# A change to a kernel

A Trainium2 kernel in raw Bass. Each change is traced through the code before it is run; then its result is given, and at the end why.

## The inputs

From the reference program:

~~~python
D_MODEL = 1024
BATCH = 1
SEQ = 256
DEPTH = 2
DEC_BATCH = 8
DEC_SEQ = 8
PAST_LEN = 2048
PAGE_SIZE = 128
HEAD_DIM = 64
N_HEADS = 8
N_KV_HEADS = 2
GROUP = N_HEADS // N_KV_HEADS
ATTN_DIM = N_HEADS * HEAD_DIM
KV_DIM = N_KV_HEADS * HEAD_DIM
WINDOW = 128
ATTN_SCALE = HEAD_DIM ** -0.5
CONV_DIM = 256
CONV_WIDTH = 3
N_MEM = 256
MEM_HEADS = 4
MEM_DIM = MEM_HEADS * HEAD_DIM
N_BRANCH = 3
IN_DIM = ATTN_DIM + 2 * KV_DIM + 3 * CONV_DIM + MEM_DIM + N_BRANCH * D_MODEL
D_FF = 2816
N_EXPERTS = 8
TOP_K = 2
N_DENSE = (DEPTH + 1) // 2
N_MOE = DEPTH // 2
ALPHA = (2 * DEPTH) ** 0.25
BETA = (8 * DEPTH) ** -0.25
LN_EPS = 1e-5
kernel_name = "hybrid_swa_sink_shortconv_memxattn_moe_deepnorm_step"
~~~

The reference program's inputs, by name, type and shape:

~~~text
x_prompt: float32 [1, 256, 1024]
x_sample: float32 [8, 8, 1024]
mem_prompt: float32 [1, 256, 1024]
cache_win_k: float32 [2, 8, 128, 2, 64]
cache_win_v: float32 [2, 8, 128, 2, 64]
cache_conv: float32 [2, 8, 2, 256]
cache_mem_k: float32 [2, 8, 256, 4, 64]
cache_mem_v: float32 [2, 8, 256, 4, 64]
w_in: float32 [2, 1024, 4864]
conv_w: float32 [2, 3, 256]
sink: float32 [2, 8]
p_attn: float32 [2, 512, 1024]
p_conv: float32 [2, 256, 1024]
p_mem: float32 [2, 256, 1024]
w_o: float32 [2, 1024, 1024]
w_mem_k: float32 [2, 1024, 256]
w_mem_v: float32 [2, 1024, 256]
ln1_g: float32 [2, 1024]
ln1_b: float32 [2, 1024]
ln2_g: float32 [2, 1024]
ln2_b: float32 [2, 1024]
ffn_w_gate: float32 [1, 1024, 2816]
ffn_w_up: float32 [1, 1024, 2816]
ffn_w_down: float32 [1, 2816, 1024]
router_w: float32 [1, 1024, 8]
router_b: float32 [1, 8]
exp_w_gate: float32 [1, 8, 1024, 2816]
exp_w_up: float32 [1, 8, 1024, 2816]
exp_w_down: float32 [1, 8, 2816, 1024]
~~~

## The kernel

This version passes the check below. Parts that the changes do not touch are left out, as marked.

~~~python
from contextlib import ExitStack
import concourse.bass as bass
from concourse import mybir
F32 = mybir.dt.float32
F32R = mybir.dt.float32r
BF16 = mybir.dt.bfloat16
I32 = mybir.dt.int32
U32 = mybir.dt.uint32
ALU = mybir.AluOpType
ACT = mybir.ActivationFunctionType
AX = mybir.AxisListType.X
P = 128
# ... lines 13 to 18 left out
T = NP + NS
HD = 64
NEG = -1.0e30
# ... lines 22 to 26 left out
NE = 8
ROUNDS = 3
PAIRS = NE // 2
UNIT = 2048
RING = 6
HI_RING = 3
HALVES = (slice(0, UNIT // 2), slice(UNIT // 2, UNIT))
RING_MOE = 11
AHEAD = HI_RING - 1
# ... lines 36 to 49 left out
STREAM = layer_units(0)[:1] + MEM_UNITS + layer_units(0)[1:] + ffn_units() + layer_units(1)
N_DENSE = len(STREAM)
UNIT_OF = {u: n for n, u in enumerate(STREAM)}
# ... lines 53 to 67 left out
NX = len(EXPERT)
NPAIR = 2 * NX
# ... lines 70 to 80 left out
GATHER_AFTER = {28: 0, 29: 1, 30: 2, 31: 3}
SCATTER_AFTER = {n: n for n in range(6)}
# ... lines 83 to 87 left out
ONE_HOT_AT = 14
# ... lines 89 to 109 left out
    after = {0: [], 1: [("event", "memk", 0, 0)], 3: []}
# ... lines 111 to 120 left out
        after[w].sort(key=lambda x: 3 if x[0] == "event" and x[1] != "probs" else order[x[0]])
# ... lines 122 to 146 left out
def build_trunk(nc, A, O):
    with ExitStack() as ctx:
# ... lines 149 to 177 left out
        mask_dec = take("mask_dec", [P, 2, 192])
# ... lines 179 to 182 left out
        small = take("small", [P, 64])
# ... lines 184 to 186 left out
        iota_i = at("iota_i", [P, P], I32, place["at"] - 4 * T)
# ... lines 188 to 190 left out
        iota_f = take("iota_f", [P, P])
        row_i = take("row_i", [P, 4], I32)
        row_f = take("row_f", [P, 4])
# ... lines 194 to 262 left out
        total_i = take("total_i", [P, 1], I32)
# ... lines 264 to 270 left out
        cnt = take("cnt", [P, 4])
# ... lines 272 to 295 left out
        ld = [sem(f"loaded{s}") for s in range(RING_MOE)]
        hi_done = sem("hi_done")
        lo_done = sem("lo_done")
        unit_done = sem("unit_done")
# ... lines 300 to 307 left out
        const = sem("const")
# ... lines 309 to 362 left out
        rt_total = sem("rt_total")
# ... lines 364 to 368 left out
        scat_mm = sem("scat_mm")
        scat_cp = sem("scat_cp")
# ... lines 371 to 374 left out
        xe_lo = sem("xe_lo")
        e_silu = sem("e_silu")
        e_h = sem("e_h")
        e_tr = sem("e_tr")
        e_hi = sem("e_hi")
        e_lo = sem("e_lo")
        y_hi = sem("y_hi")
        y_lo = sem("y_lo")
# ... lines 383 to 405 left out
        def wait_out(eng, l, tile):
            unit, last, mids = OUT_SIGNAL[tile]
            if last:
                eng.wait_ge(unit_done, UNIT_OF[layer_units(l)[unit]] + 1)
            else:
                eng.wait_ge(out_mm, l * OUT_MIDS + mids)
        def attention_out(j):
# ... lines 413 to 422 left out
            if kind == "smem":
                for a in range(2):
                    for p in range(2):
                        h = slice(64 * a, 64 * a + 64)
# ... lines 427 to 431 left out
            for kv in range(2):
                h = slice(64 * kv, 64 * kv + 64)
# ... lines 434 to 459 left out
        def _(sp):
            for t in range(2):
                sp.dma_start(xstage[:, t, :], A["x_prompt"][0, 128 * t:128 * t + 128, :]).then_inc(ld_x[t], 16)
            sp.dma_start(xstage[0:64, 2, :], A["x_sample"].rearrange("b t d -> (b t) d")).then_inc(ld_x[2], 16)
            for h in range(2):
                ks = slice(4 * h, 4 * h + 4)
                sp.dma_start(tiled(raw[0], 256)[:, ks], unit_source(STREAM[0])[:, ks]).then_inc(ld_first[h], 16)
            for n, u in enumerate(STREAM):
                if n == 0:
                    continue
                if n == 1:
                    for t in range(2):
                        sp.dma_start(mstage[:, t, :], A["mem_prompt"][0, 128 * t:128 * t + 128, :]).then_inc(ld_mem, 16)
                s = n % RING
                if n >= RING:
                    sp.wait_ge(unit_done, n - RING + 1)
                if u[0] == "pattn":
                    rows = A["p_attn"][u[1]].rearrange("(a g d) n -> a d g n", a=2, g=4)
                    for a in range(2):
                        sp.dma_start(tiled(raw[s], 512)[64 * a:64 * a + 64],
                                     rows[a, :, :, 512 * u[2]:512 * u[2] + 512]).then_inc(ld[s], 16)
                else:
# ... lines 482 to 488 stand in the diff
                if unit[0] == "d":
                    i = unit[1]
                    src = A["exp_w_down"][0][expert(e), 256 * i:256 * i + 256, :]
                    sp.dma_start(tiled(raw_moe[s], D), src.rearrange("o (k p) n -> p (o k) n", p=P)).then_inc(ld[s], 16)
                    return
# ... lines 494 to 502 stand in the diff
            sp.wait_ge(tr_mm, 2 * N_EVENTS)
            for m in range(2):
# ... lines 505 to 517 stand in the diff
                sp.wait_ge(fin_cp, t + 1)
                dst = (O["y_prompt"][0, t0:t0 + tn, :] if t < 2
                       else O["y_sample"].rearrange("b t d -> (b t) d"))
                sp.dma_start(dst, yout[0:tn, t, :]).then_inc(dma_y, 16)
            sp.wait_ge(dma_y, 16 * 3)
        @block.gpsimd
        def _(pool):
            steps = [0]
            def link(ins):
                steps[0] += 1
                ins.then_inc(pchain, 1)
                pool.wait_ge(pchain, steps[0])
            link(pool.memset(ident[:, :], 0.0))
            pool.affine_select(out=ident[:, :], in_=ident[:, :], compare_op=ALU.not_equal, fill=1.0,
                               base=0, pattern=[[-1, P]], channel_multiplier=1).then_inc(const, 1)
            pool.memset(mean_of[:, :], 1.0 / D).then_inc(const, 1)
            link(pool.memset(mask_win[:, :], 0.0))
            pool.affine_select(out=mask_win[:, 0:128], in_=mask_win[:, 0:128], compare_op=ALU.is_gt,
                               fill=NEG, base=0, pattern=[[1, P]], channel_multiplier=-1).then_inc(const, 1)
            pool.affine_select(out=mask_win[:, 128:256], in_=mask_win[:, 128:256], compare_op=ALU.is_ge,
                               fill=NEG, base=0, pattern=[[-1, P]], channel_multiplier=1).then_inc(const, 1)
            pool.memset(eps[:, :], EPS).then_inc(const, 1)
            pool.iota(row_i[:, 0:1], pattern=[[0, 1]], base=0, channel_multiplier=1).then_inc(const, 1)
            pool.iota(iota_i[:, :], pattern=[[1, P]], base=0, channel_multiplier=0).then_inc(const, 1)
# ... lines 542 to 555 left out
            pool.wait_ge(ld[UNIT_OF[MEM_UNITS[-1]]], 16)
# ... lines 557 to 572 left out
            for l in range(2):
                e0, j0 = l * N_EVENTS, l * NJ
                if l == 1:
                    pool.wait_ge(unit_done, UNIT_OF[("fd", 0, NBLK - 1)] + 1)
# ... lines 577 to 608 left out
            pool.wait_ge(unit_done, N_DENSE)
# ... lines 610 to 614 left out
            pool.memset(ygl[:, :, :].bitcast(F32), 0.0).then_inc(y_lo, 1)
            pool.affine_select(out=rank_of[:, :], in_=ones[:, :], compare_op=ALU.is_gt, fill=0.0,
                               base=0, pattern=[[1, P]], channel_multiplier=-1).then_inc(const, 1)
            pool.affine_select(out=rank_sam[:, :], in_=ones[0:64, :], compare_op=ALU.is_gt, fill=0.0,
                               base=0, pattern=[[0, 2], [1, 64]], channel_multiplier=-1).then_inc(const, 1)
            pool.wait_ge(dma_mid, 16 * (8 + 20 * 2))
            pool.wait_ge(dma_out, 16 * 4)
        CONSTS = 7
        CONST_LOADS = 18 * 16
        @block.scalar
        def _(act):
            def hi(n):
# ... lines 627 to 630 left out
                if n >= HI_RING:
                    act.wait_ge(unit_done, n - HI_RING + 1)
                act.activation(high[n % HI_RING][:, :], raw[n % RING][:, :], ACT.Copy).then_inc(hi_done, 1)
            def hi_moe(step, m):
                s = (m + MOE_FIRST) % RING_MOE
                act.wait_ge(ld[s], step * LDX_STEP + (LD_BASE[s] + 16 * (m // RING_MOE + 1)))
                act.wait_ge(unit_done, step * NPAIR + (N_DENSE + m - HI_RING + 1))
                act.activation(high[(N_DENSE + m) % HI_RING][:, :], raw_moe[s][:, :], ACT.Copy).then_inc(hi_done, 1)
# ... lines 639 to 650 left out
            act.wait_ge(const, CONSTS)
# ... lines 652 to 786 left out
            for i in range(NBLK):
                for half in range(2):
                    hi(UNIT_OF[("fg" if half == 0 else "fu", 0, i)] + AHEAD)
# ... lines 790 to 792 left out
                    if half == 1:
                        act.wait_ge(unit_done, UNIT_OF[("fg", 0, i)] + 1)
# ... lines 795 to 799 left out
            for i in range(NBLK):
                hi(UNIT_OF[("fd", 0, i)] + AHEAD)
# ... lines 802 to 804 left out
            def xtok_hi(k):
                t, half = k % 3, slice(512 * (k // 3), 512 * (k // 3) + 512)
# ... lines 807 to 811 left out
            def gathered(first, c, bank=7):
                act.wait_ge(gath_mm, first + (c + 1))
# ... lines 814 to 827 left out
            def residual(k):
                half = slice(512 * (k // 3), 512 * (k // 3) + 512)
# ... lines 830 to 833 left out
            gathered(0, 0, FIRST_BANK[0])
            for k in range(3, 6):
                residual(k)
# ... lines 837 to 862 stand in the diff
                act.activation(yout[:, t, :], acc[:, t, :], ACT.Copy, accum_out=stat[:, t, 0:1]).then_inc(sum_done, 1)
            def deviation(t):
                act.wait_ge(mean_done, t + 1)
# ... lines 866 to 876 left out
        def _(dve):
            links = [0]
            def link(ins):
                links[0] += 1
                ins.then_inc(chain, 1)
                dve.wait_ge(chain, links[0])
            def lo_moe(step, m):
                s = (m + MOE_FIRST) % RING_MOE
                dve.wait_ge(hi_done, step * NPAIR + (N_DENSE + m + 1))
                dve.tensor_tensor(low_moe[s][:, :], raw_moe[s][:, :],
                                  high[(N_DENSE + m) % HI_RING][:, :].bitcast(F32), ALU.subtract).then_inc(lo_done, 1)
            def lo(n):
                if n >= N_DENSE:
                    lo_moe(0, n - N_DENSE)
                    return
                dve.wait_ge(hi_done, n + 1)
                dve.tensor_tensor(low[n % RING][:, :], raw[n % RING][:, :],
                                  high[n % HI_RING][:, :].bitcast(F32), ALU.subtract).then_inc(lo_done, 1)
# ... lines 895 to 902 left out
            for h, (before_it, done) in enumerate(((first_hi, first_lo), (hi_done, lo_done))):
                for k in range(3 * h, 3 * h + 3):
                    start_part(k)
                dve.wait_ge(before_it, 1)
# ... lines 907 to 917 stand in the diff
                dve.wait_ge(start_tr, len(START) + 1)
# ... lines 919 to 937 stand in the diff
                dve.wait_ge(sc_mm, l * NJ + j + 1)
                if kind in ("smem", "pmem"):
                    if l * NJ + j >= 1:
                        dve.wait_ge(exp_done, l * NJ + j)
                    link(dve.tensor_reduce(small[:, 0:n], ps_sc[:, 0:n, 0:w], AX, ALU.max))
                    dve.tensor_scalar(small[:, 8:8 + n], small[:, 0:n], -SCALE, None, ALU.mult).then_inc(sc_cp, 1)
# ... lines 944 to 947 left out
                nmax, shift = small[:, 8:8 + n], small[:, 12:12 + n]
                if l == 0 and JOBS[j] == ("pwin", (0, 0)):
                    dve.wait_ge(ld_const, CONST_LOADS)
                    link(dve.tensor_scalar(sink_p[:, :, :], sink_p[:, :, :], -1.0, None, ALU.mult))
                    link(dve.tensor_scalar(sink_s[:, :, :], sink_s[:, :, :], -1.0, None, ALU.mult))
                if kind == "pwin":
                    mask = mask_win[:, 256 - w:256].unsqueeze(1).to_broadcast([P, n, w])
                    nsink = sink_p[:, l, 4 * idx[1]:4 * idx[1] + 4]
                    link(dve.scalar_tensor_tensor(sc[:, 0:n, 0:w], ps_sc[:, 0:n, 0:w], SCALE, mask, ALU.mult, ALU.add))
                else:
                    nsink = sink_s[:, l, :].unsqueeze(2).to_broadcast([P, 2, 2])
                    for kv in range(2):
                        link(dve.scalar_tensor_tensor(sc[:, 2 * kv:2 * kv + 2, 0:w], ps_sc[:, 2 * kv:2 * kv + 2, 0:w],
                                                      SCALE, mask_dec[:, :, :], ALU.mult, ALU.add))
                link(dve.tensor_reduce(small[:, 0:n], sc[:, 0:n, 0:w], AX, ALU.max))
                link(dve.tensor_scalar(small[:, 4:4 + n], small[:, 0:n], -1.0, None, ALU.mult))
                if kind == "swin":
                    v = lambda c: small[:, c:c + 4].rearrange("p (a b) -> p a b", b=2)
                    link(dve.tensor_tensor(v(8), v(4), nsink, ALU.min))
                    dve.tensor_tensor(v(12), v(8), nsink, ALU.subtract).then_inc(sc_cp, 1)
                else:
                    link(dve.tensor_tensor(nmax, small[:, 4:8], nsink, ALU.min))
                    dve.tensor_tensor(shift, nmax, nsink, ALU.subtract).then_inc(sc_cp, 1)
            def normalise(l, j):
# ... lines 972 to 974 left out
                den = small[:, 16:16 + n]
                if kind in ("pwin", "swin"):
                    link(dve.tensor_tensor(den, den, small[:, 24:28], ALU.add))
                link(dve.reciprocal(small[:, 20:20 + n], den))
                dve.tensor_tensor(sc[:, 0:n, 0:w], sc[:, 0:n, 0:w],
                                  small[:, 20:20 + n].unsqueeze(2).to_broadcast([P, n, w]), ALU.mult).then_inc(probs, 1)
# ... lines 981 to 985 left out
            def conv(l):
                dve.wait_ge(z_cp, l * 38 + 14)
                dve.wait_ge(tr_cp, l * N_EVENTS + EVENT_NO[("kvtok", 0, 0)] + 1)
                dve.wait_ge(const, CONSTS)
# ... lines 990 to 992 left out
                link(dve.tensor_tensor(uext[:, :, 2:NP + 2], c_gate[:, :, 0:NP], h[:, :, 0:NP], ALU.mult))
                for f in range(2):
                    link(dve.tensor_tensor(smp(2)[:, f], bt(c_gate)[:, f], bt(h)[:, f], ALU.mult))
                for f in range(2):
                    w = lambda j: vecs[:, 64 + 6 * l + 2 * j + f:65 + 6 * l + 2 * j + f]
                    for out, u in ((c_gate[:, f, 0:NP], lambda s: uext[:, f, s:s + NP]),
                                   (bt(c_gate)[:, f], lambda s: smp(s)[:, f])):
                        link(dve.tensor_scalar(out, u(0), w(0), None, ALU.mult))
                        link(dve.scalar_tensor_tensor(out, u(1), w(1), out, ALU.mult, ALU.add))
                        link(dve.scalar_tensor_tensor(out, u(2), w(2), out, ALU.mult, ALU.add))
                dve.tensor_tensor(c_gate[:, :, :], c_gate[:, :, :], b_gate, ALU.mult).then_inc(conv_done, 1)
# ... lines 1004 to 1008 left out
            def merge(l, kind, f):
                n = l * len(OUTS) + OUT_NO[(kind, f)]
                wait_out(dve, l, (kind, f))
                if kind == "pconv":
                    dve.scalar_tensor_tensor(merged[:, f, :], gate[:, f, :], 1.0, ps[:, n % 3, 0:T],
                                             ALU.add, ALU.mult).then_inc(merge_done, 1)
                else:
                    link(dve.scalar_tensor_tensor(gate[:, f, :], gate[:, f, :], 1.0, ps[:, n % 3, 0:T], ALU.add, ALU.mult))
                    dve.tensor_tensor(merged[:, f, :], merged[:, f, :], gate[:, f, :], ALU.add).then_inc(merge_done, 1)
            def merged_lo(l, f):
                dve.wait_ge(mh_done, KD * l + f + 1)
                dve.scalar_tensor_tensor(xl[:, f, :], merged[:, f, :], 0.5, xh[:, f, :].bitcast(F32),
                                         ALU.mult, ALU.subtract).then_inc(ml_done, 1)
            def residual(l, f):
                n = l * len(OUTS) + OUT_NO[("wo", f)]
                wait_out(dve, l, ("wo", f))
                dve.scalar_tensor_tensor(x[:, f, :], x[:, f, :], ALPHA, ps[:, n % 3, 0:T],
                                         ALU.mult, ALU.add).then_inc(resid, 1)
            def layer_norm(L, vec):
# ... lines 1028 to 1034 left out
                for f in range(KD + 1):
                    if f < KD:
                        dve.tensor_tensor(sq[:, f, :], x[:, f, :], std[:, :], ALU.mult).then_inc(normed, 1)
# ... lines 1038 to 1042 left out
                    if vec is not None and f < KD:
                        dve.wait_ge(normed, KD * L + f + 1)
                        dve.tensor_scalar(x[:, f, :], sq[:, f, :], vecs[:, vec + f:vec + f + 1],
                                          vecs[:, vec + 16 + f:vec + 17 + f], ALU.mult, ALU.add).then_inc(x_new, 1)
            def mixer(l):
                pending = None
                for i, u in enumerate(layer_units(l)):
                    if u[0] == "pattn":
                        for f in range(4 * u[2], 4 * u[2] + 4):
                            merge(l, "pattn", f)
                            if f == 1:
                                lo(UNIT_OF[u] + AHEAD)
                            if f % 4 >= 1:
                                merged_lo(l, f - 1)
                        merged_lo(l, 4 * u[2] + 3)
                        if u[2] == 1:
                            lo(UNIT_OF[u] + AHEAD)
                        continue
# ... lines 1061 to 1069 stand in the diff
                        dve.wait_ge(och_done, l + 1)
                        dve.tensor_tensor(ocl[:, :, :], hbc[:, 4:6, :], och[:, :, :].bitcast(F32), ALU.subtract).then_inc(ocl_done, 1)
                        dve.wait_ge(ocl_done, l + 1)
                    if u == ("z", l, 6):
# ... lines 1074 to 1092 left out
            for i in range(NBLK):
                lo(UNIT_OF[("fg", 0, i)] + AHEAD)
                if i >= 1:
                    ffn_low(i - 1)
                lo(UNIT_OF[("fu", 0, i)] + AHEAD)
                dve.wait_ge(ff_silu, i + 1)
                dve.wait_ge(unit_done, UNIT_OF[("fu", 0, i)] + 1)
                if i >= 2:
                    dve.wait_ge(ff_lo, i - 1)
                dve.tensor_tensor(hfull[:, i % 2, :, :], silu[:, i % 2, :, :],
                                  ps[:, 4 * (i % 2) + 2:4 * (i % 2) + 4, 0:T], ALU.mult).then_inc(ff_h, 1)
            ffn_low(NBLK - 1)
            for i in range(NBLK):
                lo(UNIT_OF[("fd", 0, i)] + AHEAD)
            for k, f in enumerate((4, 5, 6, 7, 0, 1, 2, 3)):
                if k < KD - 1:
                    dve.wait_ge(down_mm, k + 1)
                else:
                    dve.wait_ge(unit_done, UNIT_OF[("fd", 0, NBLK - 1)] + 1)
                dve.scalar_tensor_tensor(x[:, f, :], x[:, f, :], ALPHA, ps[:, f, 0:T], ALU.mult, ALU.add).then_inc(resid, 1)
# ... lines 1113 to 1118 left out
            def xtok_lo(k):
                t, half = k % 3, slice(512 * (k // 3), 512 * (k // 3) + 512)
# ... lines 1121 to 1137 left out
            experts = iota_f[:, 0:NE].unsqueeze(1).to_broadcast([P, 3, NE])
# ... lines 1139 to 1141 left out
            link(dve.tensor_tensor(chosen[:, :, :], oh1[:, :, :], oh2[:, :, :], ALU.add))
# ... lines 1143 to 1146 left out
            link(dve.scalar_tensor_tensor(posm[:, :, :], chosen[:, :, :], -65536.0, ranks, ALU.mult, ALU.add))
            for k in range(ROUNDS):
                last = dve.tensor_scalar(pos[:, :, NE * k:NE * k + NE], posm[:, :, :], 65536.0 - 128.0 * k, None, ALU.add)
            link(last)
            def one_hot(step):
                dve.tensor_copy(pcur[:, :, :], pos[:, :, bass.ds(step * 2, 2)]).then_inc(pc_done, 1)
                dve.wait_ge(pc_done, step + 1)
                slots = iota_f[:, :].unsqueeze(1).unsqueeze(1).to_broadcast([P, 3, 2, P])
                dve.tensor_tensor(onehot[:, :, :, :], slots, pcur[:, :, :].unsqueeze(3).to_broadcast([P, 3, 2, P]),
                                  ALU.is_equal).then_inc(oh_done, 1)
            def gate_columns(step):
                dve.tensor_copy(gcur[:, :, :], gates[:, :, bass.ds(step * 2, 2)]).then_inc(gcur_done, 1)
# ... lines 1159 to 1163 left out
            def tokens_lo(first, c, bank=7):
                dve.wait_ge(xe_hi, first + (c + 1))
                dve.tensor_tensor(xel[:, 2 * c:2 * c + 2, :], ps[:, bank, :].rearrange("p (f s) -> p f s", s=2 * P),
                                  xeh[:, 2 * c:2 * c + 2, :].bitcast(F32), ALU.subtract).then_inc(xe_lo, 1)
            one_hot(0)
            for k in range(1, 6):
                xtok_lo(k)
            link(dve.tensor_reduce(cnt[:, 0:1], ps[:, 1, 56:64], AX, ALU.max))
# ... lines 1172 to 1178 stand in the diff
            dve.memset(stat[:, 0, 0:1], 0.0).then_inc(e_h, 1)
            dve.memset(stat[:, 1, 0:1], 0.0).then_inc(e_lo, 1)
            dve.wait_ge(rt_exp, 1)
            link(dve.tensor_scalar(pair[:, :, 2:3], pair[:, :, 1:2], 1.0, None, ALU.add))
            link(dve.reciprocal(pair[:, :, 2:3], pair[:, :, 2:3]))
            link(dve.tensor_tensor(pair[:, :, 3:4], pair[:, :, 1:2], pair[:, :, 2:3], ALU.mult))
            dve.tensor_tensor(oh1[:, :, :], oh1[:, :, :], wide(pair[:, :, 2:3]), ALU.mult)
            link(dve.tensor_tensor(oh2[:, :, :], oh2[:, :, :], wide(pair[:, :, 3:4]), ALU.mult))
            for k in range(ROUNDS):
                last = dve.tensor_tensor(gates[:, :, NE * k:NE * k + NE], oh1[:, :, :], oh2[:, :, :], ALU.add)
            link(last)
            gate_columns(0)
            def hidden_lo(at, h):
                tiles = HIDDEN[h][1] // P
                to = slice(HID_TILE[h], HID_TILE[h] + tiles)
# ... lines 1194 to 1208 stand in the diff
                    for h in MULT_AT.get(n, ()):
                        width = HIDDEN[h][1]
                        dve.wait_ge(e_silu, at + (h + 2))
# ... lines 1212 to 1219 stand in the diff
                        dve.tensor_copy(slot[:, i, 0:T], ps[:, SLOT_BANK[i], 0:T]).then_inc(slot_cp, 1)
                    if j == 0 and n - 1 == GATES_AFTER:
# ... lines 1222 to 1239 stand in the diff
                dve.tensor_tensor(acc[:, g // 2, half], acc[:, g // 2, half], ps[:, 2 + g, :], ALU.add).then_inc(acc_done, 1)
            def minus_mean(t):
                dve.wait_ge(sum_done, t + 1)
                dve.tensor_scalar(stat[:, t, 1:2], stat[:, t, 0:1], -1.0 / D, None, ALU.mult).then_inc(mean_done, 1)
            def centre(t):
                dve.wait_ge(mean_done, t + 1)
                dve.scalar_tensor_tensor(yout[:, t, :], acc[:, t, :], stat[:, t, 1:2], gain[:, :], ALU.add, ALU.mult
                                         ).then_inc(fin_g, 1)
            def scale_shift(t):
# ... lines 1249 to 1251 left out
                dve.scalar_tensor_tensor(yout[:, t, :], yout[:, t, :], stat[:, t, 3:4], shift[:, :], ALU.mult, ALU.add
# ... lines 1253 to 1268 left out
        def _(pe):
            def product(out, wh, wl, ah, al, first, last):
                pe.matmul(out, wh, ah, start=first, stop=False)
# ... lines 1272 to 1284 left out
            pe.wait_ge(const, 1)
# ... lines 1286 to 1288 left out
            def memory():
# ... lines 1290 to 1293 left out
                for n, u in enumerate(MEM_UNITS):
                    wh, wl = weights(UNIT_OF[u])
                    if n >= 2:
                        pe.wait_ge(mem_cp, n - 1)
                    for t in range(2):
                        for k in range(KD):
                            c = slice(256 * k, 256 * k + 256)
# ... lines 1301 to 1305 left out
                    last.then_inc(unit_done, 1)
# ... lines 1307 to 1443 left out
            def mixer(l):
                for i, u in enumerate(layer_units(l)):
# ... lines 1446 to 1494 left out
                    last.then_inc(unit_done, 1)
# ... lines 1496 to 1519 left out
            pe.wait_ge(const, CONSTS)
            mixer(0)
            layer_norm(0, range(KD))
            for i in range(NBLK):
                for half, kind in enumerate(("fg", "fu")):
# ... lines 1525 to 1537 left out
                    last.then_inc(unit_done, 1)
            for i in range(NBLK):
# ... lines 1540 to 1551 left out
                last.then_inc(unit_done, 1)
# ... lines 1553 to 1565 left out
            def token_major(k):
                t0, tn = TILES[k % 3]
                for f in range(4):
                    last = turn(XT_BANK[k], slice(P * f, P * f + P), x[:, 4 * (k // 3) + f, t0:t0 + tn], tn, ident[:, :])
# ... lines 1570 to 1573 left out
            for t, (t0, tn) in enumerate(TILES):
                last = turn(1, slice(NE * t, NE * t + NE), logitT[:, t0:t0 + tn], tn, ident[0:NE, 0:NE])
# ... lines 1576 to 1579 left out
            pe.wait_ge(const, CONSTS + 2)
# ... lines 1581 to 1588 left out
            def gather(c, bank=7):
                for f in range(2):
                    cols = slice(P * (2 * c + f), P * (2 * c + f) + P)
# ... lines 1592 to 1608 left out
            def scatter(out, g, j, first, last):
                half = slice(512 * (g % 2), 512 * (g % 2) + 512)
                tokens = slot[:, j, P * (g // 2):P * (g // 2) + P]
                pe.matmul(out, tokens, ygh[:, j, half], start=first, stop=False)
                return pe.matmul(out, tokens, ygl[:, j, half], start=False, stop=last)
            pe.wait_ge(oh_done, 1)
            for c in range(4):
                pe.wait_ge(xt_lo, 3 if c < 2 else 6)
                if c:
# ... lines 1618 to 1626 stand in the diff
                    unit = EXPERT[n]
                    pe.wait_ge(lo_done, step * NPAIR + (N_DENSE + m + 1))
                    wh, wl = high[(N_DENSE + m) % HI_RING], low_moe[(m + MOE_FIRST) % RING_MOE]
                    if unit[0] == "d":
                        i = unit[1]
                        h = i // 2
                        pe.wait_ge(e_lo, at + (h + 2))
                        if i == 0:
                            pe.wait_ge(y_lo, step * 2 + (j + 1))
                        for k in range(2):
                            tile = HID_TILE[h] + 2 * (i % 2) + k
                            for half in range(2):
                                c = slice(D * k + 512 * half, D * k + 512 * half + 512)
# ... lines 1640 to 1643 left out
                    else:
                        kind, col, width, k0, nk = unit
                        newest = max(halves_of(unit))
                        if n == FIRST_UNIT[kind, newest]:
                            pe.wait_ge(e_silu if kind == "g" else e_h, at + max(newest, 1))
                        for k in range(k0, k0 + nk):
                            if j == 0 and n < 4 and k % 2 == 0:
                                pe.wait_ge(xe_lo, step * 4 + (k // 2 + 1))
                            for h in halves_of(unit):
                                wide = HIDDEN[h][1]
                                c = slice(width * (k - k0) + HIDDEN[h][0] - col, width * (k - k0) + HIDDEN[h][0] - col + wide)
                                out = ps[:, (2 if kind == "g" else 4) + h % 2, 0:wide]
                                slots = slice(P * j, P * j + P)
# ... lines 1657 to 1659 left out
                    last.then_inc(unit_done, 1)
                    if n in TURN_AFTER:
                        h = TURN_AFTER[n]
                        pe.wait_ge(e_h, at + (h + 2))
                        pe.wait_ge(e_lo, at + (h + 1))
                        if j == 0 and h == 1:
                            pe.wait_ge(slot_cp, step * 3 + 2)
# ... lines 1667 to 1684 stand in the diff
                    if j == 0 and n == GATES_AFTER:
# ... lines 1686 to 1692 stand in the diff
                            pe.wait_ge(oh_done, step + 2)
                        elif c == 1:
                            pe.wait_ge(e_silu, at + 7)
                        elif c == 2:
                            pe.wait_ge(e_h, at + 6)
# ... lines 1698 to 1710 stand in the diff
        "cache_mem_v", "w_in", "conv_w", "sink", "p_attn", "p_conv", "p_mem", "w_o", "w_mem_k", "w_mem_v",
        "ln1_g", "ln1_b", "ln2_g", "ln2_b", "ffn_w_gate", "ffn_w_up", "ffn_w_down", "router_w", "router_b",
        "exp_w_gate", "exp_w_up", "exp_w_down"]
# ... lines 1714 to 1735 left out
~~~

## The check

Each version is built for the chip and then run in the instruction-level simulator with its race detector on. The run must end, and the outputs must be finite and agree with the reference within bounds. A version can fail by a data race, a semaphore race, a deadlock, NaN or inf, wrong values, a read of memory that it has not written, or a refusal by the build. The simulator fills memory that was never written with NaN and refuses most reads of bytes that still belong to an earlier tile.

## Change 1, to the kernel above

~~~diff
--- before.py
+++ after.py
@@ -482,7 +482,7 @@
                     src = unit_source(u)
                     sp.dma_start(tiled(raw[s], src.shape[2]), src).then_inc(ld[s], 16)
             def expert(e):
-                return slice(0, 1) if isinstance(e, int) else bass.ds(e, 1)
+                return slice(e, e + 1) if isinstance(e, int) else bass.ds(e, 1)
             def expert_unit(e, m):
                 unit = EXPERT[m % NX]
                 s = (m + MOE_FIRST) % RING_MOE
@@ -494,9 +494,9 @@
                 kind, at, width, k, nk = unit
                 src = A["exp_w_gate" if kind == "g" else "exp_w_up"][0][expert(e), P * k:P * (k + nk), at:at + width]
                 sp.dma_start(tiled(raw_moe[s], width), src.rearrange("o (k p) n -> p (o k) n", p=P)).then_inc(ld[s], 16)
-            def pair_of_experts(step):
+            def pair_of_experts(step, before=0, first=False, final=False):
                 experts = [(step * 2 + i) % NE for i in range(3)]
-                for m in range(2, NPAIR + 2):
+                for m in range(2, NPAIR if final else NPAIR + 2):
                     sp.wait_ge(unit_done, step * NPAIR + (N_DENSE - RING_MOE + m + 1))
                     expert_unit(experts[m // NX], m)
             sp.wait_ge(pv_mm, 2 * NJ)
@@ -505,13 +505,14 @@
                 expert_unit(0, m)
             sp.wait_ge(unit_done, N_DENSE)
             sp.wait_ge(dma_mid, 16 * (8 + 20 * 2))
-            with sp.Fori(0, PAIRS - 1) as step:
-                pair_of_experts(step)
+            pair_of_experts(0, first=True)
             sp.wait_ge(rt_total, 1)
-            total = sp.value_load(total_i[0:1, 0:1], min_val=PAIRS, max_val=ROUNDS * PAIRS)
-            with sp.Fori(PAIRS - 1, total) as step:
-                pair_of_experts(step)
-            sp.wait_ge(unit_done, total * NPAIR + (N_DENSE - RING_MOE + 5))
+            loops = sp.value_load(total_i[0:1, 0:1], min_val=PAIRS - 3, max_val=ROUNDS * PAIRS - 3)
+            with sp.Fori(0, loops) as before:
+                pair_of_experts(before + 1, before)
+            pair_of_experts(loops + 1, loops)
+            pair_of_experts(loops + 2, loops + 1, final=True)
+            sp.wait_ge(unit_done, loops * NPAIR + (N_DENSE + 3 * NPAIR - RING_MOE + 5))
             for buf, name in ((gain, "ln2_g"), (shift, "ln2_b")):
                 sp.dma_start(buf[:, :], A[name][1:2, :].to_broadcast([P, D])).then_inc(ld_gb, 16)
             for t, (t0, tn) in enumerate(TILES):
@@ -837,26 +838,32 @@
             for c in range(1, 4):
                 gathered(0, c, FIRST_BANK[c])
             act.activation(row_f[:, 2:3], eps[:, 0:1], ACT.Copy).then_inc(e_silu, 1)
-            act.wait_ge(rt_total, 1)
-            total = act.value_load(total_i[0:1, 0:1], min_val=PAIRS, max_val=ROUNDS * PAIRS)
-            with act.Fori(0, total) as step:
+            def pair_of_experts(step, before=0, first=False, final=False):
                 act.activation(row_f[:, 3:4], eps[:, 0:1], ACT.Silu)
                 for m in range(NPAIR):
                     j, n = divmod(m, NX)
-                    hi_moe(step, m + AHEAD)
+                    if not final or m + AHEAD < NPAIR:
+                        hi_moe(step, m + AHEAD)
                     if n in SILU_AT:
                         h = SILU_AT[n]
                         act.activation(sil[:, h % 2, 0:HIDDEN[h][1]], ps[:, 2 + h % 2, 0:HIDDEN[h][1]],
                                        ACT.Silu).then_inc(e_silu, 1)
                     if n - 1 in TURN_AFTER:
                         hidden_hi(step * 12 + 6 * j, TURN_AFTER[n - 1])
-                    if j == 1 and n - 1 in GATHER_AFTER:
+                    if j == 1 and not final and n - 1 in GATHER_AFTER:
                         gathered(step * 4 + 4, GATHER_AFTER[n - 1], GATHER_BANK[GATHER_AFTER[n - 1]])
                     if n == NX - 1:
                         act.wait_ge(unit_done, step * NPAIR + (N_DENSE + m + 1))
                         act.wait_ge(slot_cp, step * 3 + 3)
                         act.activation(ygh[:, j, :], ps[:, 0:2, :].rearrange("p b n -> p (b n)"), ACT.Copy,
                                        scale=gs[:, j:j + 1]).then_inc(y_hi, 1)
+            pair_of_experts(0, first=True)
+            act.wait_ge(rt_total, 1)
+            loops = act.value_load(total_i[0:1, 0:1], min_val=PAIRS - 3, max_val=ROUNDS * PAIRS - 3)
+            with act.Fori(0, loops) as before:
+                pair_of_experts(before + 1, before)
+            pair_of_experts(loops + 1, loops)
+            pair_of_experts(loops + 2, loops + 1, final=True)
             act.activation(row_f[:, 2:3], eps[:, 0:1], ACT.Sqrt)
             def total_of(t):
                 act.wait_ge(acc_done, 2 * t + 2)
@@ -907,11 +914,28 @@
                 dve.tensor_tensor(low[0][:, HALVES[h]], raw[0][:, HALVES[h]],
                                   high[0][:, HALVES[h]].bitcast(F32), ALU.subtract).then_inc(done, 1)
             lo(1)
+            def masks():
+                dve.wait_ge(const, CONSTS)
+                link(dve.tensor_scalar(row_i[:, 1:2], row_i[:, 0:1], 7, None, ALU.bitwise_and))
+                link(dve.tensor_scalar(row_i[:, 2:3], row_i[:, 0:1], 5, None, ALU.logical_shift_right))
+                link(dve.tensor_copy(row_f[:, 0:2], row_i[:, 1:3]))
+                link(dve.tensor_copy(iota_f[:, :], iota_i[:, :]))
+                for bg in range(2):
+                    first, last_key = row_f[:, 2:3], row_f[:, 3:4]
+                    link(dve.tensor_scalar(mask_dec[:, bg, 0:128], iota_f[:, :], row_f[:, 0:1], NEG, ALU.is_le, ALU.mult))
+                    link(dve.tensor_scalar(first, row_f[:, 1:2], 8.0, 32.0 * bg, ALU.mult, ALU.add))
+                    link(dve.tensor_tensor(last_key, first, row_f[:, 0:1], ALU.add))
+                    link(dve.tensor_scalar(mask_dec[:, bg, 128:192], iota_f[:, 0:64], first, NEG, ALU.is_lt, ALU.mult))
+                    link(dve.tensor_scalar(small[:, 0:64], iota_f[:, 0:64], last_key, NEG, ALU.is_gt, ALU.mult))
+                    link(dve.tensor_tensor(mask_dec[:, bg, 128:192], mask_dec[:, bg, 128:192], small[:, 0:64], ALU.add))
             def memory():
                 for k in range(X_STARTS, len(START)):
                     start_part(k)
+                lo(AHEAD)
                 for n, u in enumerate(MEM_UNITS):
                     lo(UNIT_OF[u] + AHEAD)
+                    if n == 0:
+                        masks()
                     dve.wait_ge(unit_done, UNIT_OF[u] + 1)
                     dve.tensor_copy((mtok if n < 2 else mv)[:, n % 2, :, :],
                                     ps[:, MEM_BANK[n], :].rearrange("p (t c) -> p t c", c=256)).then_inc(mem_cp, 1)
@@ -919,19 +943,6 @@
                 dve.tensor_copy(vecs[:, :], ps[:, 7, 0:76]).then_inc(vconst, 1)
                 dve.wait_ge(start_lo, X_STARTS)
                 link(dve.tensor_tensor(x[:, :, :], xh[:, :, :].bitcast(F32), xl[:, :, :].bitcast(F32), ALU.add))
-            dve.wait_ge(const, CONSTS)
-            link(dve.tensor_scalar(row_i[:, 1:2], row_i[:, 0:1], 7, None, ALU.bitwise_and))
-            link(dve.tensor_scalar(row_i[:, 2:3], row_i[:, 0:1], 5, None, ALU.logical_shift_right))
-            link(dve.tensor_copy(row_f[:, 0:2], row_i[:, 1:3]))
-            link(dve.tensor_copy(iota_f[:, :], iota_i[:, :]))
-            for bg in range(2):
-                first, last_key = row_f[:, 2:3], row_f[:, 3:4]
-                link(dve.tensor_scalar(mask_dec[:, bg, 0:128], iota_f[:, :], row_f[:, 0:1], NEG, ALU.is_le, ALU.mult))
-                link(dve.tensor_scalar(first, row_f[:, 1:2], 8.0, 32.0 * bg, ALU.mult, ALU.add))
-                link(dve.tensor_tensor(last_key, first, row_f[:, 0:1], ALU.add))
-                link(dve.tensor_scalar(mask_dec[:, bg, 128:192], iota_f[:, 0:64], first, NEG, ALU.is_lt, ALU.mult))
-                link(dve.tensor_scalar(small[:, 0:64], iota_f[:, 0:64], last_key, NEG, ALU.is_gt, ALU.mult))
-                link(dve.tensor_tensor(mask_dec[:, bg, 128:192], mask_dec[:, bg, 128:192], small[:, 0:64], ALU.add))
             def scores(l, j):
                 kind, idx = JOBS[j]
                 n, w = job_shape(kind, idx)
@@ -1061,9 +1072,10 @@
                     if u[0] in ("pconv", "pmem"):
                         for f in range(KD):
                             merge(l, u[0], f)
-                    lo(UNIT_OF[u] + AHEAD)
                     if l == 0 and i == 0:
                         memory()
+                    else:
+                        lo(UNIT_OF[u] + AHEAD)
                     if u == ("z", l, 6):
                         conv(l)
                     if u == ("z", l, 8):
@@ -1172,7 +1184,7 @@
             link(dve.tensor_scalar(cnt[:, 1:2], cnt[:, 0:1], 128.0, float(PAIRS), ALU.is_gt, ALU.mult))
             link(dve.tensor_scalar(cnt[:, 2:3], cnt[:, 0:1], 256.0, float(PAIRS), ALU.is_gt, ALU.mult))
             link(dve.tensor_tensor(cnt[:, 3:4], cnt[:, 1:2], cnt[:, 2:3], ALU.add))
-            link(dve.tensor_scalar(cnt[:, 3:4], cnt[:, 3:4], float(PAIRS), None, ALU.add))
+            link(dve.tensor_scalar(cnt[:, 3:4], cnt[:, 3:4], float(PAIRS - 3), None, ALU.add))
             dve.tensor_copy(total_i[:, :], cnt[:, 3:4]).then_inc(rt_total, 1)
             for c in range(4):
                 tokens_lo(0, c, FIRST_BANK[c])
@@ -1194,15 +1206,13 @@
                 dve.wait_ge(e_hi, at + (h + 1))
                 dve.tensor_tensor(hel[:, to, :], ps[:, 6, 0:P * tiles].rearrange("p (f s) -> p f s", s=P),
                                   heh[:, to, :].bitcast(F32), ALU.subtract).then_inc(e_lo, 1)
-            def add_back(first, g):
+            def add_back(count, g):
                 half = slice(512 * (g % 2), 512 * (g % 2) + 512)
-                dve.wait_ge(scat_mm, first + (g + 1))
+                dve.wait_ge(scat_mm, count + (g + 1))
                 dve.tensor_tensor(acc[:, g // 2, half], acc[:, g // 2, half], ps[:, SCATTER_BANK[g], :],
                                   ALU.add).then_inc(scat_cp, 1)
             dve.wait_ge(acc_cp, 6)
-            dve.wait_ge(rt_total, 1)
-            total = dve.value_load(total_i[0:1, 0:1], min_val=PAIRS, max_val=ROUNDS * PAIRS)
-            with dve.Fori(0, total) as step:
+            def pair_of_experts(step, before=0, first=False, final=False):
                 for m in range(NPAIR):
                     j, n = divmod(m, NX)
                     at = step * 12 + 6 * j
@@ -1212,8 +1222,8 @@
                         dve.wait_ge(unit_done, step * NPAIR + (N_DENSE + NX * j + LAST_UNIT["u", h] + 1))
                         dve.tensor_tensor(sil[:, h % 2, 0:width], sil[:, h % 2, 0:width], ps[:, 4 + h % 2, 0:width],
                                           ALU.mult).then_inc(e_h, 1)
-                    if j == 0 and n - 1 in SCATTER_AFTER:
-                        add_back(step * 6, SCATTER_AFTER[n - 1])
+                    if j == 0 and not first and n - 1 in SCATTER_AFTER:
+                        add_back(before * 6, SCATTER_AFTER[n - 1])
                     if j == 0 and n - 1 in SLOTS_AFTER:
                         i = SLOTS_AFTER[n - 1]
                         dve.wait_ge(slot_mm, step * 3 + (i + 1))
@@ -1222,18 +1232,26 @@
                         dve.wait_ge(slot_mm, step * 3 + 3)
                         dve.tensor_reduce(gs[:, :], ps[:, 7, 0:4].rearrange("p (j c) -> p j c", c=2), AX, ALU.add
                                           ).then_inc(slot_cp, 1)
-                    lo_moe(step, m + AHEAD)
+                    if not final or m + AHEAD < NPAIR:
+                        lo_moe(step, m + AHEAD)
                     if n - 1 in TURN_AFTER:
                         hidden_lo(at, TURN_AFTER[n - 1])
-                    if j == 1 and n == ONE_HOT_AT:
+                    if j == 1 and not final and n == ONE_HOT_AT:
                         one_hot(step + 1)
                         gate_columns(step + 1)
-                    if j == 1 and n - 1 in GATHER_AFTER:
+                    if j == 1 and not final and n - 1 in GATHER_AFTER:
                         tokens_lo(step * 4 + 4, GATHER_AFTER[n - 1], GATHER_BANK[GATHER_AFTER[n - 1]])
                     if n == NX - 1:
                         dve.wait_ge(y_hi, step * 2 + (j + 1))
                         dve.scalar_tensor_tensor(ygl[:, j, :], ps[:, 0:2, :].rearrange("p b n -> p (b n)"), gs[:, j:j + 1],
                                                  ygh[:, j, :].bitcast(F32), ALU.mult, ALU.subtract).then_inc(y_lo, 1)
+            pair_of_experts(0, first=True)
+            dve.wait_ge(rt_total, 1)
+            loops = dve.value_load(total_i[0:1, 0:1], min_val=PAIRS - 3, max_val=ROUNDS * PAIRS - 3)
+            with dve.Fori(0, loops) as before:
+                pair_of_experts(before + 1, before)
+            pair_of_experts(loops + 1, loops)
+            pair_of_experts(loops + 2, loops + 1, final=True)
             def last_add(g):
                 half = slice(512 * (g % 2), 512 * (g % 2) + 512)
                 dve.wait_ge(fin_mm, g + 1)
@@ -1618,9 +1636,7 @@
                     pe.wait_ge(acc_cp, c)
                 gather(c, FIRST_BANK[c])
             pe.wait_ge(acc_cp, 6)
-            pe.wait_ge(rt_total, 1)
-            total = pe.value_load(total_i[0:1, 0:1], min_val=PAIRS, max_val=ROUNDS * PAIRS)
-            with pe.Fori(0, total) as step:
+            def pair_of_experts(step, before=0, first=False, final=False):
                 for m in range(NPAIR):
                     j, n = divmod(m, NX)
                     at = step * 12 + 6 * j
@@ -1667,18 +1683,19 @@
                         for f in range(HIDDEN[h][1] // P):
                             last = pe.transpose(ps[:, 6, P * f:P * f + P], sil[:, h % 2, P * f:P * f + P], ident[:, :])
                         last.then_inc(e_tr, 1)
-                    if j == 0 and n in SCATTER_AFTER:
+                    if j == 0 and not first and n in SCATTER_AFTER:
                         g = SCATTER_AFTER[n]
                         if g == 0:
                             pe.wait_ge(y_lo, step * 2 + 1)
                             pe.wait_ge(xe_lo, step * 4 + 4)
                         elif g >= 3:
-                            pe.wait_ge(scat_cp, step * 6 + (g - 2))
+                            pe.wait_ge(scat_cp, before * 6 + (g - 2))
                         scatter(ps[:, SCATTER_BANK[g], :], g, 0, True, False)
                         scatter(ps[:, SCATTER_BANK[g], :], g, 1, False, True).then_inc(scat_mm, 1)
                     if j == 0 and n in SLOTS_AFTER:
                         if SLOTS_AFTER[n] == 0:
-                            pe.wait_ge(scat_cp, step * 6 + 6)
+                            if not first:
+                                pe.wait_ge(scat_cp, before * 6 + 6)
                         else:
                             pe.wait_ge(e_lo, at + 2)
                         slots_of(SLOTS_AFTER[n])
@@ -1686,7 +1703,7 @@
                         pe.wait_ge(slot_cp, step * 3 + 1)
                         pe.wait_ge(gc_done, step + 1)
                         gates_of()
-                    if j == 1 and n in GATHER_AFTER:
+                    if j == 1 and not final and n in GATHER_AFTER:
                         c = GATHER_AFTER[n]
                         if c == 0:
                             pe.wait_ge(slot_cp, step * 3 + 3)
@@ -1698,13 +1715,19 @@
                         else:
                             pe.wait_ge(xe_lo, step * 4 + 5)
                         gather(c, GATHER_BANK[c])
-            pe.wait_ge(e_h, total * 12 + 1)
-            pe.wait_ge(e_lo, total * 12 + 1)
-            pe.wait_ge(xe_lo, total * 4 + 4)
-            pe.wait_ge(y_lo, total * 2)
+            pair_of_experts(0, first=True)
+            pe.wait_ge(rt_total, 1)
+            loops = pe.value_load(total_i[0:1, 0:1], min_val=PAIRS - 3, max_val=ROUNDS * PAIRS - 3)
+            with pe.Fori(0, loops) as before:
+                pair_of_experts(before + 1, before)
+            pair_of_experts(loops + 1, loops)
+            pair_of_experts(loops + 2, loops + 1, final=True)
+            pe.wait_ge(e_h, loops * 12 + 37)
+            pe.wait_ge(e_lo, loops * 12 + 37)
+            pe.wait_ge(y_lo, loops * 2 + 6)
             for g in range(6):
                 scatter(ps[:, 2 + g, :], g, 0, True, False)
-            pe.wait_ge(y_lo, total * 2 + 1)
+            pe.wait_ge(y_lo, loops * 2 + 7)
             for g in range(6):
                 scatter(ps[:, 2 + g, :], g, 1, False, True).then_inc(fin_mm, 1)
 _INS = ["x_prompt", "x_sample", "mem_prompt", "cache_win_k", "cache_win_v", "cache_conv", "cache_mem_k",
~~~

### Trace

1. Hunks in order.
- SP `expert(e)`: an int now slices `e:e+1`.
- SP `pair_of_experts`: new arguments; `final` stops at `NPAIR`; touches `ld`, `raw_moe`, `unit_done`.
- SP driver: pair 0, then `rt_total`, `value_load`, `Fori(0, loops)`, two trailing pairs; final `unit_done` threshold rewritten.
- ACT: same split; `final` drops the last two `hi_moe` and the gathers.
- DVE start: masks become `masks()`, called inside `memory()`; `lo(AHEAD)` moves behind the start parts. Touches `row_i`, `row_f`, `iota_f`, `mask_dec`, `small`.
- DVE `mixer`: the first `lo` becomes an else branch.
- DVE count: `PAIRS` becomes `PAIRS - 3`.
- DVE pair: `add_back` skipped in the first pair, counted by `before`; `final` drops lo, one-hot and tokens.
- PE: scatter and its waits skipped in the first pair, gather skipped in the last; tail thresholds rewritten, `xe_lo` tail wait removed.

2. Trip count. `NE = 8`, so `PAIRS = 4`. With at most 128 tokens per expert, `cnt[:, 3:4]` is 0 + 1 = 1, so `loops = 1`: pairs 0, 1, then 2 and 3. This is four, the old minimum. With all rounds it is 4 + 4 + 1 = 9, giving pairs 0 to 11, the old maximum. `min_val=1`, `max_val=9` match.

3. SP indices. Pair 0 has int experts 0, 1, 2. The old `slice(0, 1)` would have been wrong for 1 and 2; the new slice is right, and `expert_unit(0, m)` still reads expert 0. In the loop `before + 1` is a run-time value and takes `bass.ds`. Each non-final pair loads m = 2 to NPAIR+1, so units 0 and 1 of the next pair are ready. The final pair loads 2 to NPAIR-1. Does a consumer want the two missing units? ACT and DVE use `if not final or m + AHEAD < NPAIR`, dropping exactly m = NPAIR-2 and NPAIR-1. PE's last need is `lo_done` for m = NPAIR-1, made at m = NPAIR-3. The counts close.

4. Tail thresholds. Put total = loops + 3. `total * 12 + 1` is `loops * 12 + 37`; `total * 2` is `loops * 2 + 6`; plus one is `+ 7`; SP's `total * NPAIR` is `loops * NPAIR + 3 * NPAIR`. All equal. The dropped `xe_lo >= total * 4 + 4` would now hang, since the final pair makes no gather; dropping it is required. Could the tail scatter hit banks 2 to 7 still being read? Banks 2 and 3 are read by silu, which precedes the `e_h` product; banks 4 and 5 by that product; bank 6 before `e_lo`; slots and bank 7 by DVE instructions before the `y_lo` increment. The waits on `e_h`, `e_lo` and `y_lo` cover these.

5. Scatter counts. Pair 0 makes no `scat_mm` or `scat_cp`. Pair 1 has `before = 0`: `add_back` waits for 1 to 6, PE waits `scat_cp` 1 to 3 for g = 3 to 5, then 6 before slots. Pair 2 (loops = 1) has `before = 1`: 7 to 12. The final one has `before = 2`: 13 to 18. Matching on both engines. For g = 0 the wait is `y_lo >= step * 2 + 1`; at step 1 that is 3, the memset plus two. Right. The skipped trip scattered zeroed `ygl`, so no contribution is lost provided its partner `ygh` was zero too; the zeroing lines 610 to 614 are left out, but the skipped trip has no earlier expert result to add.

6. Waits lost with the skipped scatter. Pool's memset signals `y_lo`, and PE used to wait for 1 before the first scatter. Can a Pool memset now race with `slot` or `ygl` writes of pair 0? PE waits `const >= CONSTS + 2` before routing. The seven early increments are ident, mean, two masks, eps, row_i and iota, so 9 needs both affine selects that follow the memset. The Trainium skill's GPSIMD reference says an instruction completes when all eight cores are done and each core goes on only after its own share, so those completions imply the earlier memsets. The first `d` unit also waits `y_lo >= 1`. Closed.

Another loss is `scat_cp >= 6` before slot 0. Its bank has no scatter in pair 0; the remaining possible reader is the first gather. Units with n < 4 wait `xe_lo` up to k // 2 + 1; whether they reach k = 7 before slot 0 depends on left-out tables, though the old trip had `xe_lo >= 4` at its first scatter. Each gate or up group must cover every k before its silu or product, so `xe_lo = 4` is reached within the earliest group. That leaves a small unknown only if slots come before it.

7. Removed `rt_total` at the head. PE: can it overwrite bank 1 while `tensor_reduce(cnt[:, 0:1], ps[:, 1, 56:64])` runs? The first unit's k = 0 waits `xe_lo >= 1`, which DVE increments in `tokens_lo`, after the linked count chain. PE therefore starts behind the reduction anyway. ACT: before silu it writes only `row_f[:, 3:4]` and `high` slots; `hi_moe(0, 2)` waits `unit_done >= N_DENSE`, the slot's old reader. Silu follows a `hi_moe` waiting for the preceding units, themselves behind `xe_lo`. Must `total_i` survive pair 0? The old SP read it after queueing three pairs of loads while the other engines were in the loop, so its bytes already had to survive. Every engine waits `rt_total` directly before its read.

8. Register slices. `one_hot(step + 1)` reaches step 11 at most: `ds(22, 2)`, ending at 24 = NE * ROUNDS. The final pair skips it, so the access past the third round disappears. For pair 0, `ds(2, 2)` is an int form of what `one_hot(0)` already uses.

9. Dropped `hi_moe` in the final pair also drops a `unit_done` wait. Does a late `hidden_hi` depend on it? At n = NX-2 it would have required units through n-1; the transposes behind the `e_tr` of a `hidden_hi` at any n are issued after unit n-1, and the Trainium skill's TensorE page says MATMULs finish in program order. DVE's product has its own `unit_done` wait, and the last ACT copy waits for unit m + 1. The lines inside `hidden_hi` are left out, but an `e_tr` wait suffices.

10. DVE start. Old order: masks, lo(2), start parts, lo(3). New: start parts, lo(2), lo(3), masks. `lo_done` is still incremented in unit order, and the else avoids a second lo(2). Could start parts wait on lo(2)? Unit 2 is the second memory unit, behind the start transposes; ACT's `hi` waits only on loads and `unit_done`. No cycle appears. `masks()` waits `const >= 7`, which Pool reaches without DVE. The first readers, `mask_dec` and `small`, are in `scores`, after `memory()`.

11. Alias: `iota_i` sits at `place["at"] - 4 * T`, on top of another buffer, and is now read later, after unit 0 is done. If that buffer is written during unit 0 or the start parts, `iota_i` can be overwritten before this read, and an unordered write is a race. The overlaid name is left out; it is T floats wide, placed after `small`, which does not identify it. ACT's early uses of `row_f`, if any, are left out too. This is the open risk.

12. Weighing: every printed count agrees, and no certain fault was met. The riskiest access is `iota_i` read late in `masks()`; among printed ones, PE starting pair 0 without `rt_total`, closed by `pe.wait_ge(xe_lo, step * 4 + (k // 2 + 1))`. The forecast is a pass, with a race over the overlay as the remaining way to fail.

Verdict before the run: it passes the check (chance of passing: 80 in 100).

### Result

The version passed the check. It also gave the right result on a Trainium2 chip.

## Why change 1 passed

A near version deadlocked:

~~~text
DeadlockException: Deadlock detected!
simulate(): machine quiescent with 15 timeline(s) still parked — deadlock:
  The program has branches, so an instruction said to be still to come may never run.
  Core 0: ACT is stuck at I-3253 (Activation, kernel.py:815): gath_mm (Sem190) is 4 and must be >= 5. Everything found on this core that adds to it has run; PE I-12921 (Matmult, ke
~~~

From that version to this one (the hunks that bear on the fault; 8 others are left out):

~~~diff
--- before.py
+++ after.py
@@ -851,5 +851,5 @@
                     if n - 1 in TURN_AFTER:
                         hidden_hi(step * 12 + 6 * j, TURN_AFTER[n - 1])
-                    if j == 1 and not last and n - 1 in GATHER_AFTER:
+                    if j == 1 and not final and n - 1 in GATHER_AFTER:
                         gathered(step * 4 + 4, GATHER_AFTER[n - 1], GATHER_BANK[GATHER_AFTER[n - 1]])
                     if n == NX - 1:
@@ -1637,5 +1637,5 @@
                 gather(c, FIRST_BANK[c])
             pe.wait_ge(acc_cp, 6)
-            def pair_of_experts(step, before=0, first=False, last=False):
+            def pair_of_experts(step, before=0, first=False, final=False):
                 for m in range(NPAIR):
                     j, n = divmod(m, NX)
@@ -1704,5 +1704,5 @@
                         pe.wait_ge(gc_done, step + 1)
                         gates_of()
-                    if j == 1 and not last and n in GATHER_AFTER:
+                    if j == 1 and not final and n in GATHER_AFTER:
                         c = GATHER_AFTER[n]
                         if c == 0:
~~~

The easiest place to break was a Python name on PE. The shared body takes a flag for the final pair, and the PE body itself assigns `last`: `last = pe.transpose(ps[:, 6, P * f:P * f + P], ...)`, and `last.then_inc(unit_done, 1)` after each unit. The near version called the flag `last`, so these assignments overwrote it. By j == 1 it held an instruction instead of `False`. The message shows that this object counted as true, so `not last` was false and PE emitted no gather even in pair 0.

The message fits. The four gathers before the pairs give `gath_mm` 4. In pair 0 ACT, whose printed body never assigns `last`, calls `gathered(step * 4 + 4, ...)` with c = 0 and waits for 0 + 4 + 0 + 1 = 5. Everything found that adds to the semaphore had run, so ACT stayed parked.

The passing version names the flag `final`; no printed line of the PE body assigns it, so `if j == 1 and not final and n in GATHER_AFTER:` holds on PE in exactly the pairs where the ACT and DVE guards hold. The deciding rule is Python scoping, from the code: assigning to a parameter inside a function replaces it. The other risk, shifted counts, closes by total = loops + 3.

The trace in hindsight. The forecast was right. Steps 2 to 5 decided it, and their counts recompute: loops = 1 gives four pairs, loops = 9 gives twelve, and `scat_cp` reaches 18 in pair 3. No step tested whether the new flag survives the PE body, which is what the near version got wrong; step 12 named other accesses as riskiest.
Step 9 is false in "the last ACT copy waits for unit m + 1": the threshold is `step * NPAIR + (N_DENSE + m + 1)`, a count that unit m completes.
Step 6 (slot before the first group) and step 11 (overlay of `iota_i`) rested on left-out lines, as did step 9 on `hidden_hi`. The checker raised no race on any of them; the correct chip result does not prove ordering there.

To carry over. When a loop body becomes a Python function with mode flags, check that no assignment in the body reuses a flag's name, and that a semaphore's producer and waiter still evaluate the same guard on every engine.
